# A change to a kernel

A Trainium2 kernel in raw Bass for eight cores. Each change is traced through the code before it is run; then its result is given, and at the end why.

## The inputs

From the reference program:

~~~python
D_MODEL = 1024
BATCH = 16
SEQ = 2048
DEPTH = 2
N_META = 16
POOL_WINDOWS = (2, 4, 8, 16)
POOL_GROUP = 128
POOL_WIDTH = POOL_GROUP * len(POOL_WINDOWS)
N_HEADS = 16
QK_NOPE = 64
QK_ROPE = 32
V_DIM = 64
Q_RANK = 256
KV_RANK = 128
QK_DIM = QK_NOPE + QK_ROPE
ATT_WIDTH = N_HEADS * V_DIM
SM_SCALE = QK_DIM ** -0.5
ROPE_THETA = 10000.0
Q_BLOCK = 128
D_FF = -(-8 * D_MODEL // (3 * 256)) * 256
NORM_EPS = 1e-6
MASK_VALUE = -1e30
IN_SIZES = (POOL_WIDTH, Q_RANK, KV_RANK, QK_ROPE, D_MODEL, D_MODEL)
D_IN = POOL_WIDTH + Q_RANK + KV_RANK + QK_ROPE + 2 * D_MODEL
IN_OFFSETS = (POOL_WIDTH,
              POOL_WIDTH + Q_RANK,
              POOL_WIDTH + Q_RANK + KV_RANK,
              POOL_WIDTH + Q_RANK + KV_RANK + QK_ROPE,
              POOL_WIDTH + Q_RANK + KV_RANK + QK_ROPE + D_MODEL)
kernel_name = "hybrid_pool_mla_gated_block"
def setup_inputs(seed: int = 0) -> dict:
    key = jax.random.key(seed)
    ks = jax.random.split(key, 20)
    def w(k, shape, fan_in):
        return jax.random.normal(k, shape, jnp.float32) * (fan_in ** -0.5)
    def gain(k, shape):
        return 1.0 + 0.05 * jax.random.normal(k, shape, jnp.float32)
    return {
        "x": jax.random.normal(ks[0], (BATCH, SEQ, D_MODEL), jnp.float32),
        "meta_tokens": jax.random.normal(ks[1], (N_META, D_MODEL), jnp.float32),
        "norm_mix_g": gain(ks[2], (DEPTH, D_MODEL)),
        "w_in": w(ks[3], (DEPTH, D_MODEL, D_IN), D_MODEL),
        "pool_w": w(ks[4], (DEPTH, len(POOL_WINDOWS), POOL_GROUP, POOL_GROUP), POOL_GROUP),
        "pool_scale": gain(ks[5], (DEPTH, POOL_WIDTH)),
        "q_norm_g": gain(ks[6], (DEPTH, Q_RANK)),
        "kv_norm_g": gain(ks[7], (DEPTH, KV_RANK)),
        "w_uq": w(ks[8], (DEPTH, Q_RANK, N_HEADS * QK_DIM), Q_RANK),
        "w_ukv": w(ks[9], (DEPTH, KV_RANK, N_HEADS * (QK_NOPE + V_DIM)), KV_RANK),
        "w_pa": w(ks[10], (DEPTH, POOL_WIDTH, D_MODEL), POOL_WIDTH),
        "w_pb": w(ks[11], (DEPTH, ATT_WIDTH, D_MODEL), ATT_WIDTH),
        "w_o": w(ks[12], (DEPTH, D_MODEL, D_MODEL), D_MODEL),
        "norm_ffn_g": gain(ks[13], (DEPTH, D_MODEL)),
        "w_gate": w(ks[14], (DEPTH, D_MODEL, D_FF), D_MODEL),
        "w_up": w(ks[15], (DEPTH, D_MODEL, D_FF), D_MODEL),
        "w_down": w(ks[16], (DEPTH, D_FF, D_MODEL), D_FF),
        "final_norm_g": gain(ks[17], (D_MODEL,)),
    }
~~~

## The kernel

This version passes the check below. Parts that the changes do not touch are left out, as marked.

~~~python
import collections
import numpy as np
from contextlib import ExitStack
import concourse.bass as bass
import concourse.mybir as mybir
from concourse.bass_utils import run_bass_kernel_spmd
F32 = mybir.dt.float32
BF16 = mybir.dt.bfloat16
AF = mybir.ActivationFunctionType
ALU = mybir.AluOpType
D = 1024
KC = 8
NM = 16
SEQ = 2048
L = NM + SEQ
LP = 17 * 128
NS = 2
NCORES = 8
DEPTH = 2
# ... lines 20 to 25 left out
NT_LAYER = 34
TW = 4096
KT = [(128 * i, 128) for i in range(17)]
T512 = [(0, 512), (512, 512), (1024, 512), (1536, 512), (2048, 16)]
QB = [(0, 512), (512, 512), (1024, 512), (1536, 512), (2048, 16)]
VW = 66
BLK = 344
NB = 6
# ... lines 34 to 37 left out
SM_GMIX, SM_GFFN, SM_PSC, SM_QG, SM_KVG, SM_GFIN, SM_N = 0, 8, 16, 20, 22, 23, 31
# ... lines 39 to 41 left out
def blocks_of(t0, n):
    return range(t0 // BLK, (min(t0 + n, L) - 1) // BLK + 1)
PASSES = [(0, (0, 1)), (0, (2, 3, 4)), (1, tuple(range(5))), (2, tuple(range(5))), (3, tuple(range(5)))]
VISITS = [(p, n, hd, qbs) for p, (n, qbs) in enumerate(PASSES) for hd in range(NH)]
def attention_tiles():
    tiles, spans = [], []
    for v, (p, n, hd, qbs) in enumerate(VISITS):
        begin = len(tiles)
        for qb in qbs:
            q0, qn = QB[qb]
            if qn == 16:
                tiles.append((v, qb, None, True, True))
            else:
                nk = (q0 + qn) // 128
                tiles += [(v, qb, ki, ki == 0, ki == nk - 1) for ki in range(nk)]
        spans.append((begin, len(tiles)))
    return tiles, spans
TILES, TILE_SPAN = attention_tiles()
def key_parts(v):
    return (0, 1) if VISITS[v][3] == (0, 1) else (0, 1, 2, 3, 4)
# ... lines 62 to 67 left out
class Plan:
# ... lines 69 to 91 left out
    def count(self):
        self.nth, self.nth_of = {}, {}
        kinds, of = collections.Counter(), collections.Counter()
        for st in self.steps:
            kinds[st[0]] += 1
            of[st[:2]] += 1
            assert st not in self.nth, st
            self.nth[st] = kinds[st[0]]
            self.nth_of[st] = of[st[:2]]
    @staticmethod
    def weight_order():
        order = [(0, TW, ("z", 1, 0, NB - 1, 3)), (3, TW, ("u", 0, 3, 1))]
        for k, (s, l, sp) in enumerate(SPANS):
            base = l * NT_LAYER
            order += [(base + 4 + j, 3072, ("pb", k, j, 1)) for j in range(KC)]
            order += [(base + 12 + i, TW, ("wo", k, 1, 4 * i + 3)) for i in range(2)]
            order += [(base + 14 + i, TW, ("fu", k, 2 * i + 1, 1)) for i in range(FC // 2)]
            order += [(base + 25 + m, FC * 128, ("dn", k, m, 1)) for m in range(KC)]
            if k + 1 < len(SPANS):
                order.append((SPANS[k + 1][1] * NT_LAYER + 3, TW, ("u", k + 1, 3, 1)))
            if l + 1 < DEPTH:
                order.append((base + NT_LAYER, TW, ("z", s, l + 1, 2 * sp + 1, 3)))
        return order
    def place_weights(self):
        ends = [LAT_ENDS, -1, -1]
        self.buffer, self.before, self.turn_of = [0], [None], [1]
# ... lines 118 to 135 left out
    def take(self, idx, name, most=3):
        t = self.taken
        assert self.weights[t][0] == idx, (t, self.weights[t], idx)
        self.taken += 1
        self.ask(t + most)
        assert self.asked > t
        self.tile_of[name] = t
    def emit(self, step):
        assert step not in self.emitted, step
# ... lines 145 to 163 left out
        for cost, st in steps:
# ... lines 165 to 168 left out
        t, cost, st = self.lanes[lane].popleft()
# ... lines 170 to 214 left out
                hold = 0.0
                x = fill[j]
                j += 1
                done_f += x[0]
            x[1]()
            c = x[2] if len(x) > 2 else x[0]
            if c:
                self.passed(c)
    def projections(self, v):
        p, n, hd, qbs = VISITS[v]
# ... lines 225 to 237 stand in the diff
            if i == 1 and len(value_parts(v)) == 1:
                out.append(v_unit(0))
            if i >= 2 and len(value_parts(v)) == 3:
                out.append(v_unit(i - 2))
        return out
    def attention(self, v0, v1, ahead, drain):
        def score(t):
            b = (0, 1, 2, 7)[self.sring % (4 if self.deep else 3)]
            self.sring += 1
            self.in_bank(b, ("score", t))
            self.emit(("score", t))
        def values(t):
            v, qb, ki, first, final = TILES[t]
            hd = VISITS[v][2]
# ... lines 252 to 256 left out
            if final:
                self.emit(("finish", v, qb))
                if hd % 2 == 1:
# ... lines 260 to 269 left out
        def step(t):
            later(t - LAG + 1)
            if t < TILE_SPAN[v1 - 1][1]:
                score(t)
# ... lines 274 to 280 left out
        def tile_cost(t):
            v, qb, ki, first, final = TILES[t]
            return 17 * 27.0 if ki is None else mm_ns(1, 512 - max(0, ki * 128 - QB[qb][0]))
        def value_cost(t):
            v, qb, ki, first, final = TILES[t]
            return 17 * 29.0 if ki is None else 29.0 * (4 - max(0, ki - QB[qb][0] // 128))
        units = []
        for v in range(v0, v1):
            begin, end = TILE_SPAN[v]
# ... lines 290 to 295 left out
            assert not nxt
# ... lines 297 to 311 left out
    def latents(self, s, l, i, split):
# ... lines 313 to 321 left out
        def q_norm():
            if split:
                self.emit(("zsq", s, l, i, 2))
            self.group("qn", s, l, i)
            soon("q", [(590.0, ("cq", s, l, i, j)) for j in range(2)])
        def k_norm():
            self.group("kn", s, l, i)
            soon("k", [(590.0, ("ck", s, l, i)), (2100.0, ("rope", s, l, i))])
# ... lines 330 to 346 left out
    def first_alone(self, count):
        do = self.emit
# ... lines 349 to 369 left out
        do(("wa", 0, 0))
        do(("wa", 1, 1))
# ... lines 372 to 512 left out
    def turn_units(self, k):
        s, l, sp = SPANS[k]
        last = l == DEPTH - 1
        do = self.emit
# ... lines 517 to 535 left out
        u0, t0 = self.latents(s, l + 1, 2 * sp, False)
        u1, t1 = self.latents(s, l + 1, 2 * sp + 1, False)
        return (u[:1] + tile + u[1:3] + nrm[:1] + u[3:4] + nrm[1:] + u[4:] + ready(0) + u0 + t0 + ready(1) + u1 + t1
# ... lines 539 to 566 left out
    def query_blocks(i):
        return [qb for qb, (q0, qn) in enumerate(QB) if q0 < (i + 1) * BLK and q0 + qn > i * BLK]
# ... lines 569 to 617 left out
    def normed(self, e, b):
        return self.nth[("nrm", b, e, KC - 1)]
class Engine:
    def __init__(self, eng):
        self.do = eng
        self.seen = {}
    def wait_ge(self, sem, value):
        if self.seen.get(sem.name, 0) < value:
            self.seen[sem.name] = value
            self.do.wait_ge(sem, value)
def masked(qb, ki):
    return ki is None or ki * 128 >= QB[qb][0]
def build_program():
    nc = bass.Bass("TRN2", target_bir_lowering=False)
    dram = lambda n, s, d, k: nc.dram_tensor(n, s, d, kind=k).ap()
    xT = dram("xT", [NS, D, SEQ], F32, "ExternalInput")
    metaT = dram("metaT", [128, KC * NM], F32, "ExternalInput")
    wst = dram("wst", [DEPTH * NT_LAYER, 128, TW], F32, "ExternalInput")
    smalls_d = dram("smalls", [128, DEPTH * SM_N], F32, "ExternalInput")
    poolw_d = dram("poolw", [DEPTH, 4, 128, 128], F32, "ExternalInput")
    rope_d = dram("rope", [128, L], F32, "ExternalInput")
# ... lines 639 to 642 left out
    nS = dram("nS", [NS * DEPTH, NB, 128, KC * BLK], BF16, "Internal")
    bS = dram("bS", [NS * DEPTH, 128, KC, L], BF16, "Internal")
    fS = dram("fS", [DEPTH, KC, 128, 512], BF16, "Internal")
    P = Plan()
    use, nth, nth_of = P.use, P.nth, P.nth_of
    mask_nth = {}
    for st in P.steps:
        if st[0] == "score" and masked(*TILES[st[1]][1:3]):
            mask_nth[st[1]] = len(mask_nth) + 1
    ffn_order = [st[1:] for st in P.steps if st[0] == "ff"]
# ... lines 653 to 659 stand in the diff
        sems = lambda n, k: [sem("%s%d" % (n, i)) for i in range(k)]
        rope = sbt("rope", [128, L], F32)
        ones = sbt("ones", [128, 128], BF16)
        ident = sbt("ident", [128, 128], BF16)
        meta = sbt("meta", [128, KC * NM], F32)
        meta3 = meta[:, :].rearrange("p (c t) -> p c t", c=KC)
        smalls = sbt("smalls", [128, DEPTH * SM_N], F32)
        invc = sbt("invc", [128, 64], F32)
        WB = [sbt("wb%d" % i, [128, TW], BF16) for i in range(3)]
        WA = [sbt("wa%d" % i, [128, 1536], BF16) for i in range(2)]
        cqn_t = [sbt("cqn%d" % s, [128, 2 * L], BF16) for s in range(NS)]
# ... lines 671 to 677 stand in the diff
        PT = [sbt("pt%d" % i, [128, 512], BF16) for i in range(NPT)]
        rc = [sbt("rc%d" % i, [128, 4], F32) for i in range(2)]
        bp_t = sbt("bp", [128, 17 * 128], BF16)
        bp = bp_t[:, :].rearrange("p (k d) -> p k d", k=17)
        bst = [sbt("bst%d" % i, [128, 512], BF16) for i in range(2)]
        h_t = sbt("h", [128, 2 * KC * BLK], F32)
        h = h_t[:, :].rearrange("p (b c t) -> p b c t", b=2, c=KC)
        hn_t = sbt("hn", [128, 2 * KC * BLK], BF16)
        hn = hn_t[:, :].rearrange("p (b c t) -> p b c t", b=2, c=KC)
        bx_t = sbt("bx", [128, 2 * KC * BLK], BF16)
        bx = bx_t[:, :].rearrange("p (b c t) -> p b c t", b=2, c=KC)
        reg = sbt("act", [128, FC * SPAN], BF16)
# ... lines 690 to 696 left out
        U = reg[:, 32 * BLK:32 * BLK + 4 * UW].rearrange("p (g t) -> p g t", g=4)
        halo = sbt("halo", [128, 64], BF16)
        halo3 = halo[:, :].rearrange("p (g t) -> p g t", g=4)
        wsl = sbt("wsl", [128, 4], F32)
        nx_t = sbt("nx", [128, 2 * KC * BLK], BF16)
        nx = nx_t[:, :].rearrange("p (b c t) -> p b c t", b=2, c=KC)
        rstd = [sbt("rstd%d" % i, [128, BLK], F32) for i in range(2)]
        eab = [sbt("eab%d" % i, [128, 2 * BLK], F32) for i in range(2)]
        sg = [sbt("sg%d" % i, [128, BLK], F32) for i in range(2)]
        zb_t = sbt("zb", [128, 4 * BLK], F32)
        zb = zb_t[:, :].rearrange("p (c t) -> p c t", c=4)
# ... lines 708 to 715 stand in the diff
        h_in, hn_in, bx_in, x_in = sems("h_in", 2), sems("hn_in", 2), sems("bx_in", 2), sems("x_in", 4)
        meta_in, smalls_in, rope_in = sem("meta_in"), sem("smalls_in"), sem("rope_in")
        invc_in, ident_in, poolw_in = sem("invc_in"), sem("ident_in"), sems("poolw_in", DEPTH)
        wpa_in, fold_scaled, fold_stored = sems("wpa_in", DEPTH), sem("fold_scaled"), sems("fold_stored", DEPTH)
        n_stored, h_stored, b_stored = sems("n_stored", 2), sems("h_stored", 2), sems("b_stored", 2)
        init_done, meta_done, kr_done, rc_done = sem("init_done"), sem("meta_done"), sem("kr_done"), sem("rc_done")
        nrm_done, cq_done, ck_done = sem("nrm_done"), sem("cq_done"), sem("ck_done")
        rt_done, rope_done = sem("rt_done"), sem("rope_done")
        halo_done, scan_done, fix_done, pool_done = sem("halo_done"), sem("scan_done"), sem("fix_done"), sem("pool_done")
        merged_done = sem("merged_done")
# ... lines 726 to 729 left out
        def full(name):
            b, u = use[name]
            return ps_full[b], u
        def out(name):
            b, u = use[name]
            return ps_out[b], u
# ... lines 736 to 748 left out
        def q_done(s, l, t0, w):
            return cq_done, nth[("cq", s, l, blocks_of(t0, w)[-1], 1)]
        def kv_done(s, l, t0, w):
            return ck_done, nth[("ck", s, l, blocks_of(t0, w)[-1])]
# ... lines 753 to 758 left out
        def _(eng):
            pe = Engine(eng)
            def chain(o, pairs):
                for i, (a, c) in enumerate(pairs):
                    ins = pe.do.matmul(o, a, c, start=i == 0, stop=i == len(pairs) - 1)
                return ins
            for st in P.steps:
                kind = st[0]
                if st in use:
                    bank, turn = use[st]
                    ps = PS[bank]
                    pe.wait_ge(ps_out[bank], turn - 1)
                if kind in "qkv":
                    _, v, i = st
# ... lines 773 to 816 stand in the diff
                    t = st[1]
                    v, qb, ki, first, final = TILES[t]
                    f = v % 2
                    q0, qn = QB[qb]
                    bank, turn = use[("pv", v, qb)]
                    pt = PT[t % NPT]
                    if first:
                        pe.wait_ge(ps_out[bank], turn - 1)
                    if masked(qb, ki):
                        pe.wait_ge(mask_done, mask_nth[t])
                    else:
                        pe.wait_ge(*out(("score", t)))
                    if ki is None:
                        pe.wait_ge(*out(("v", v, 2)))
                        for i in range(17):
                            kn = KT[i][1]
                            ins = pe.do.matmul(PS[bank][0:16, 0:65], pt[0:kn, i * 16:(i + 1) * 16], Vh[f][0:kn, i, 0:65],
                                               start=i == 0, stop=i == 16)
                    else:
                        if ki % 8 == 0:
                            pe.wait_ge(*out(("v", v, ki // 8)))
                        s0 = max(0, ki - q0 // 128)
                        for u in range(s0, 4):
                            ins = pe.do.matmul(PS[bank][:, u * 65:(u + 1) * 65], pt[:, (u - s0) * 128:(u - s0 + 1) * 128],
                                               Vh[f][:, ki, 0:65], start=first and u == s0, stop=final and u == 3)
                    if final:
                        ins.then_inc(ps_full[bank], 1)
                elif kind == "turn":
# ... lines 845 to 847 left out
                    if qb == 4:
                        ins = pe.do.matmul(ps[:, 0:16], bp[0:16, 16, :], ident[0:16, 0:16], start=True, stop=True)
                    else:
                        for u in range(4):
                            ins = pe.do.matmul(ps[:, u * 128:(u + 1) * 128], bp[:, qb * 4 + u, :], ident[:, :],
                                               start=True, stop=True)
                    ins.then_inc(ps_full[bank], 1)
                elif kind == "sum":
                    _, e, b = st
                    pe.wait_ge(init_done, 1)
                    pe.wait_ge(sq_done, nth[("sq", b, e, KC - 1)])
                    chain(ps[:, :BLK], [(ones[:, :], nx[:, b, m, :]) for m in range(KC)]).then_inc(ps_full[bank], 1)
                elif kind == "z":
# ... lines 861 to 865 left out
                    chain(ps[:, :BLK], [(wv[:, c, j * 128:(j + 1) * 128], nx[:, i % 2, c, :])
                                        for c in range(KC)]).then_inc(ps_full[bank], 1)
                elif kind == "qn":
                    _, s, l, i = st
                    if ("zsq", s, l, i, 1) in nth:
                        pe.wait_ge(zsq_done, nth[("zsq", s, l, i, 1)])
# ... lines 872 to 874 left out
                    chain(ps[:, :BLK], [(ones[:, :], sqq[0][:, :]), (ones[:, :], sqq[1][:, :])]).then_inc(ps_full[bank], 1)
                elif kind == "kn":
                    _, s, l, i = st
                    if ("zsq", s, l, i, 2) in nth:
                        pe.wait_ge(zsq_done, nth[("zsq", s, l, i, 2)])
                    else:
                        pe.wait_ge(*out(("z", s, l, i, 2)))
                    chain(ps[:, :BLK], [(ones[:, :], sqq[2][:, :])]).then_inc(ps_full[bank], 1)
                elif kind == "u":
# ... lines 884 to 888 left out
                    chain(ps[:, :BLK], [(wv[:, c, g * 128:(g + 1) * 128], hn[:, b, c, :])
                                        for c in range(KC)]).then_inc(ps_full[bank], 1)
                elif kind == "fold":
# ... lines 892 to 894 left out
                    chain(ps[:, :], [(poolw[:, l, g, :], wpa[l][:, g, half * 512:(half + 1) * 512])]).then_inc(ps_full[bank], 1)
                elif kind in ("ga", "gb", "pa", "pb"):
# ... lines 897 to 899 left out
                    if kind in ("ga", "gb"):
                        wv = wt[:, 0:2048].rearrange("p (w k c) -> p w k c", w=2, k=8)[:, 0 if kind == "ga" else 1]
                        pe.wait_ge(hn_in[b], 16 * nth_of[("ld_n", b, k)])
                        ins = chain(ps[:, :BLK], [(wv[:, c, :], hn[:, b, c, :]) for c in range(8)])
                    elif kind == "pa":
                        wv = wt[:, 3072:3584].rearrange("p (k c) -> p k c", k=4)
                        pe.wait_ge(pool_done, nth[("pool", k, 3)])
                        ins = chain(ps[:, :BLK], [(wv[:, c, :], yT[:, c, b * BLK:(b + 1) * BLK]) for c in range(4)])
                    else:
                        wv = wt[:, 2048:3072].rearrange("p (k c) -> p k c", k=8)
                        pe.wait_ge(bx_in[b], 16 * nth_of[("ld_b", b, k)])
                        ins = chain(ps[:, :BLK], [(wv[:, c, :], bx[:, b, c, :]) for c in range(8)])
                    ins.then_inc(ps_full[bank], 1)
                elif kind == "wo":
# ... lines 914 to 917 left out
                    pe.wait_ge(merged_done, nth[("pb", k, KC - 1, b)])
                    chain(ps[:, :BLK], [(wv[:, c, m % 4 * 128:(m % 4 + 1) * 128], merged[:, c, b * BLK:(b + 1) * BLK])
                                        for c in range(KC)]).then_inc(ps_full[bank], 1)
                elif kind in ("fg", "fu"):
# ... lines 922 to 926 left out
                    chain(ps[:, :BLK], [(wv[:, i, :], hn[:, b, i, :]) for i in range(KC)]).then_inc(ps_full[bank], 1)
                elif kind == "dn":
# ... lines 929 to 933 left out
                    chain(ps[:, :BLK], [(wv[:, c, :], actT[:, c, b * BLK:(b + 1) * BLK])
                                        for c in range(FC)]).then_inc(ps_full[bank], 1)
        @block.scalar
        def _(eng):
            act = Engine(eng)
            stored = [0, 0]
            def fn(o, i, f, **kw):
                return act.do.activation(out=o, in_=i, func=f, **kw)
            for st in P.steps:
# ... lines 943 to 945 left out
                    ps = PS[bank]
                if kind == "st_n":
                    stored[st[1]] += 1
                elif kind == "score":
                    t = st[1]
                    v, qb, ki, first, final = TILES[t]
                    cols = 272 if ki is None else QB[qb][1] - max(0, ki * 128 - QB[qb][0])
                    act.wait_ge(*full(st))
                    fn(PT[t % NPT][:, :cols], ps[:, :cols], AF.Exp, scale=SM_SCALE).then_inc(ps_out[bank], 1)
                elif kind == "k" and on_act(st):
# ... lines 956 to 962 stand in the diff
                    act.wait_ge(*full(st))
                    fn(Vh[v % 2][:, 8 * i:8 * i + cnt, 0:64], ps[:, :cnt * 64].rearrange("p (k d) -> p k d", k=cnt),
                       AF.Copy).then_inc(ps_out[bank], 1)
                elif kind == "turn" and on_act(st):
                    _, r, v, qb = st
                    qn = QB[qb][1]
                    act.wait_ge(b_stored[r], 16 * (nth_of[st] - 1))
                    act.wait_ge(*full(st))
                    fn(bst[r][:, :qn], ps[:, :qn], AF.Copy).then_inc(ps_out[bank], 1)
                elif kind == "sq":
# ... lines 973 to 977 left out
                    else:
# ... lines 979 to 984 left out
                            act.wait_ge(h_in[b], 16 * nth_of[("ld_m", b, s, i)])
                        if i >= 2:
                            act.wait_ge(*full(("z", s, 0, i - 2, 3)))
                        elif s == 1:
                            act.wait_ge(*full(("z", 0, 0, NB - 2 + i, 3)))
                    act.wait_ge(n_stored[b], 16 * stored[b])
                    fn(nx[:, b, m, :], h[:, b, m, :], AF.Square).then_inc(sq_done, 1)
                elif kind in ("sum", "qn", "kn"):
                    if kind == "sum":
                        r, n, done = rstd[st[2]], D, rstd_done
# ... lines 995 to 1000 stand in the diff
                elif kind == "z":
                    _, s, l, i, j = st
                    if j < 3 and ("zsq", s, l, i, 0) not in nth:
                        act.wait_ge(*((cq_done, nth[("cq", s, l, i, 0)] - 1) if j < 2 else (ck_done, nth[("ck", s, l, i)] - 1)))
                        act.wait_ge(*full(st))
                        fn(zb[:, j, :], ps[:, :BLK], AF.Copy)
                        fn(sqq[j][:, :], ps[:, :BLK], AF.Square).then_inc(ps_out[bank], 1)
                elif kind == "zsq":
                    _, s, l, i, j = st
                    act.wait_ge(*out(("z", s, l, i, j)))
                    fn(sqq[j][:, :], zb[:, j, :], AF.Square).then_inc(zsq_done, 1)
                elif kind == "u":
                    _, k, g, b = st
                    if k:
                        act.wait_ge(pool_done, nth[("pool", k - 1, g)])
                    act.wait_ge(*full(st))
                    lo = 16 + b * BLK
                    fn(U[:, g, lo:lo + BLK], ps[:, :BLK], AF.Copy).then_inc(ps_out[bank], 1)
                elif kind in ("ga", "gb"):
                    _, k, j, b = st
                    s, l, sp = SPANS[k]
                    if j:
                        act.wait_ge(merged_done, nth[("pb", k, j - 1, b)])
                    else:
                        if k:
                            act.wait_ge(merged_done, nth[("pb", k - 1, KC - 1, b)])
                        if b == 0 and wsum_of(k) == 1:
                            act.wait_ge(pool_done, nth[("pool", k, 3)])
                    act.wait_ge(*full(st))
                    o = 0 if kind == "ga" else BLK
                    fn(eab[b][:, o:o + BLK], ps[:, :BLK], AF.Tanh, scale=0.5).then_inc(ps_out[bank], 1)
                elif kind == "ft":
                    _, k, c, b = st
                    z = nth[("ff", k, c, b)] - 1
                    if z >= 2:
                        act.wait_ge(*out(("fu",) + ffn_order[z - 2]))
                    act.wait_ge(*full(("fg", k, c, b)))
                    fn(sg[z % 2][:, :], PS[use[("fg", k, c, b)][0]][:, :BLK], AF.Tanh, scale=0.5).then_inc(ft_done, 1)
        @block.vector
        def _(eng):
            dve = Engine(eng)
            def tt(o, a, c, op):
                return dve.do.tensor_tensor(out=o, in0=a, in1=c, op=op)
            def stt(o, a, s, c, op0, op1):
                return dve.do.scalar_tensor_tensor(out=o, in0=a, scalar=s, in1=c, op0=op0, op1=op1)
# ... lines 1046 to 1054 stand in the diff
                kind = st[0]
                if st in use:
                    bank, turn = use[st]
                    ps = PS[bank]
                if kind == "ld_x":
                    c = st[1]
                    dve.wait_ge(meta_in, 16)
                    copy(h[:, 0, c:c + 2, 0:NM], meta3[:, c:c + 2, :]).then_inc(meta_done, 1)
                elif kind == "meta":
                    _, b, k = st
                    if k == "lat":
                        dve.wait_ge(nrm_done, P.normed(("mix", 0, NB - 2), 0))
                    else:
                        dve.wait_ge(*h_loaded(k, 0))
                    copy(h[:, 0, :, 0:NM], meta3).then_inc(meta_done, 1)
                elif kind == "kr":
                    v = st[1]
                    p, n, hd, qbs = VISITS[v]
# ... lines 1073 to 1081 stand in the diff
                    dve.wait_ge(rope_in, 16)
                    dve.wait_ge(*full(st))
                    copy(QhT[v % 2][0:64, t0:t0 + w], ps[0:64, :w])
                    tt(QhT[v % 2][64:128, t0:t0 + w], ps[64:128, :w], rope[64:128, t0:t0 + w],
                       ALU.mult).then_inc(ps_out[bank], 1)
                elif kind == "k" and not on_act(st):
# ... lines 1088 to 1094 stand in the diff
                    dve.wait_ge(*full(st))
                    copy(Vh[v % 2][:, 8 * i:8 * i + cnt, 0:64],
                         ps[:, :cnt * 64].rearrange("p (k d) -> p k d", k=cnt)).then_inc(ps_out[bank], 1)
                elif kind == "turn" and not on_act(st):
                    _, r, v, qb = st
                    qn = QB[qb][1]
                    dve.wait_ge(b_stored[r], 16 * (nth_of[st] - 1))
                    dve.wait_ge(*full(st))
                    copy(bst[r][:, :qn], ps[:, :qn]).then_inc(ps_out[bank], 1)
                elif kind == "finish":
# ... lines 1105 to 1108 left out
                    dve.wait_ge(*full(("pv", v, qb)))
                    if qb == 4:
                        dve.do.reciprocal(out=rc[r][0:16, 0:1], in_=PS[bank][0:16, 64:65]).then_inc(rc_done, 1)
                        dve.wait_ge(rc_done, nth[st])
                        ins = dve.do.tensor_scalar(out=bp[0:16, 16, o:o + 64], in0=PS[bank][0:16, 0:64],
                                                   scalar1=rc[r][0:16, 0:1], scalar2=None, op0=ALU.mult)
                    else:
                        v = PS[bank][:, 0:260].rearrange("p (u d) -> p u d", u=4)
                        dve.do.reciprocal(out=rc[r][:, :], in_=v[:, :, 64]).then_inc(rc_done, 1)
                        dve.wait_ge(rc_done, nth[st])
                        ins = tt(bp[:, qb * 4:qb * 4 + 4, o:o + 64], v[:, :, 0:64],
                                 rc[r][:, :].unsqueeze(2).broadcast_to([128, 4, 64]), ALU.mult)
                    ins.then_inc(ps_out[bank], 1)
                elif kind == "nrm":
                    _, b, e, c = st
                    if e[0] == "mix":
                        dst, g = nx, sm(0, SM_GMIX + c)
                    elif e[0] == "ffn":
                        dst, g = hn, sm(SPANS[e[1]][1], SM_GFFN + c)
                    else:
                        l = SPANS[e[1]][1]
                        dst, g = (h, sm(l, SM_GFIN + c)) if l == DEPTH - 1 else (nx, sm(l + 1, SM_GMIX + c))
                    dve.wait_ge(smalls_in, 16)
                    dve.wait_ge(rstd_done, nth[("sum", e, b)])
                    stt(dst[:, b, c, :], h[:, b, c, :], g, rstd[b][:, :], ALU.mult, ALU.mult).then_inc(nrm_done, 1)
                elif kind == "z":
                    _, s, l, i, j = st
                    if j == 3:
                        dve.wait_ge(*full(st))
                        copy(zb[0:64, 3, :], ps[0:64, :BLK]).then_inc(ps_out[bank], 1)
                    elif ("zsq", s, l, i, 0) in nth:
                        dve.wait_ge(*full(st))
                        copy(zb[:, j, :], ps[:, :BLK]).then_inc(ps_out[bank], 1)
                elif kind == "cq":
                    _, s, l, i, j = st
                    dve.wait_ge(rq_done, nth[("qn", s, l, i)])
                    stt(cqn[s][:, j, i * BLK:(i + 1) * BLK], zb[:, j, :], sm(l, SM_QG + j), rq[:, :],
                        ALU.mult, ALU.mult).then_inc(cq_done, 1)
                elif kind == "ck":
                    _, s, l, i = st
                    dve.wait_ge(rk_done, nth[("kn", s, l, i)])
                    stt(ckvn[s][:, i * BLK:(i + 1) * BLK], zb[:, 2, :], sm(l, SM_KVG), rk[:, :],
                        ALU.mult, ALU.mult).then_inc(ck_done, 1)
                elif kind == "rope":
                    _, s, l, i = st
                    t0 = i * BLK
                    dve.wait_ge(rope_in, 16)
                    dve.wait_ge(*out(("z", s, l, i, 3)))
                    tt(rt[0], zb[0:32, 3, :], rope[0:32, t0:t0 + BLK], ALU.mult)
                    tt(rt[1], zb[32:64, 3, :], rope[32:64, t0:t0 + BLK], ALU.mult).then_inc(rt_done, 1)
                    dve.wait_ge(rt_done, nth[st])
                    tt(kr[64 * s:64 * s + 32, t0:t0 + BLK], rt[0], rt[1], ALU.add)
                    tt(kr[64 * s + 32:64 * s + 64, t0:t0 + BLK], rt[0], rt[1], ALU.add).then_inc(rope_done, 1)
                elif kind == "halo":
                    k = st[1]
                    if k:
                        dve.wait_ge(*full(("dn", k - 1, KC - 1, 1)))
                    if SPANS[k][2] == 0:
                        for g in range(4):
                            dve.do.memset(U[:, g, 0:16], 0.0)
                        dve.do.memset(wsl[:, :], 0.0).then_inc(halo_done, 1)
                    else:
                        for g in range(4):
                            ins = copy(U[:, g, 0:16], halo3[:, g, :])
                        ins.then_inc(halo_done, 1)
                elif kind == "scan":
# ... lines 1175 to 1177 left out
                    dve.wait_ge(pool_done, nth[("pool", k, g)] - 1)
# ... lines 1179 to 1182 left out
                elif kind == "pool":
                    _, k, g = st
                    ws, wnd = wsum[wsum_of(k)], POOL_W[g]
                    dve.wait_ge(scan_done, nth[("scan", k, g)])
                    copy(wsl[:, g:g + 1], ws[:, SPAN - 1:SPAN])
# ... lines 1188 to 1191 left out
                    copy(halo3[:, g, :], U[:, g, UW - 16:UW])
                    stt(yT[:, g, :], ws, 1.0 / wnd, U[:, g, 16:UW], ALU.mult, ALU.subtract).then_inc(pool_done, 1)
                elif kind == "fold_w":
# ... lines 1195 to 1197 left out
                    for g in range(4):
                        ins = dve.do.tensor_scalar(out=poolw[:, l, g, :], in0=poolw[:, l, g, :], scalar1=sm(l, SM_PSC + g),
                                                   scalar2=None, op0=ALU.mult)
                    ins.then_inc(fold_scaled, 1)
                elif kind == "fold":
                    _, l, g, half = st
                    dve.wait_ge(*full(st))
                    copy(folded[l][:, 4 * half:4 * half + 4, g, :],
                         ps[:, :].rearrange("p (j n) -> p j n", j=4)).then_inc(ps_out[bank], 1)
                elif kind == "pa":
                    _, k, j, b = st
                    dve.wait_ge(*out(("ga", k, j, b)))
                    dve.wait_ge(*full(st))
                    stt(eab[b][:, 0:BLK], eab[b][:, 0:BLK], 1.0, ps[:, :BLK], ALU.add, ALU.mult).then_inc(ps_out[bank], 1)
                elif kind == "pb":
                    _, k, j, b = st
                    dve.wait_ge(*out(("gb", k, j, b)))
                    dve.wait_ge(*full(st))
                    stt(eab[b][:, BLK:], eab[b][:, BLK:], 1.0, ps[:, :BLK], ALU.add, ALU.mult).then_inc(ps_out[bank], 1)
# ... lines 1217 to 1221 left out
                elif kind == "wo":
                    _, k, b, m = st
                    dve.wait_ge(*h_loaded(k, b))
                    if ("meta", 0, k) in nth:
                        dve.wait_ge(meta_done, 4 + nth[("meta", 0, k)])
                    dve.wait_ge(*full(st))
                    stt(h[:, b, m, :], ps[:, :BLK], 0.5, h[:, b, m, :], ALU.mult, ALU.add).then_inc(ps_out[bank], 1)
                elif kind == "fp":
                    _, k, c, b = st
                    z = nth[("ff", k, c, b)] - 1
                    bank, turn = use[("fg", k, c, b)]
                    dve.wait_ge(ft_done, nth[("ft", k, c, b)])
                    stt(sg[z % 2][:, :], sg[z % 2][:, :], 1.0, PS[bank][:, :BLK], ALU.add, ALU.mult).then_inc(ps_out[bank], 1)
                elif kind == "ff":
                    _, k, c, b = st
                    z = nth[st] - 1
                    bank, turn = use[("fu", k, c, b)]
                    dve.wait_ge(*full(("fu", k, c, b)))
                    dve.wait_ge(*out(("fg", k, c, b)))
                    tt(actT[:, c, b * BLK:(b + 1) * BLK], sg[z % 2][:, :], PS[bank][:, :BLK],
                       ALU.mult).then_inc(ps_out[bank], 1)
                elif kind == "dn":
                    _, k, m, b = st
                    dve.wait_ge(*full(st))
                    stt(h[:, b, m, :], ps[:, :BLK], 0.5, h[:, b, m, :], ALU.mult, ALU.add).then_inc(ps_out[bank], 1)
        @block.gpsimd
        def _(eng):
            pool = Engine(eng)
            for st in P.steps:
# ... lines 1251 to 1253 left out
                elif kind == "w":
                    _, i, t = st
                    idx, w, _ = P.weights[t]
                    if P.before[t] is not None:
                        pool.wait_ge(*full(P.weights[P.before[t]][2]))
                    pool.do.dma_start(out=WB[i][:, :w], in_=wst[idx, :, :w]).then_inc(w_in[i], 16)
# ... lines 1260 to 1263 left out
                elif kind == "wa":
                    _, i, g = st
                    p, n, hd, qbs = VISITS[4 * g]
# ... lines 1267 to 1269 left out
                    elif g >= 2:
                        pool.wait_ge(*full(final_projection(4 * (g - 2) + 3)))
                    t = g % 4
                    pool.do.dma_start(out=WA[i][:, :], in_=wst[l * NT_LAYER + 1 + t // 2, :, t % 2 * 1536:(t % 2 + 1) * 1536]
# ... lines 1274 to 1276 left out
                elif kind == "fold_ld":
                    for l in range(DEPTH):
                        pool.do.dma_start(out=poolw[:, l], in_=poolw_d[l].rearrange("g d c -> d g c")).then_inc(poolw_in[l], 16)
                    for l in range(DEPTH):
                        pool.do.dma_start(out=(hn_t, bx_t)[l][:, 0:TW], in_=wst[l * NT_LAYER + 33]).then_inc(wpa_in[l], 16)
                elif kind == "score":
                    t = st[1]
                    v, qb, ki, first, final = TILES[t]
                    if masked(qb, ki):
                        m0, mw = (256, 16) if ki is None else (0, 128)
                        ap = PT[t % NPT][:, m0:m0 + mw]
                        pool.wait_ge(*out(st))
                        pool.do.affine_select(out=ap, in_=ap, pattern=[[1, mw]], compare_op=ALU.is_ge, fill=0.0, base=0,
                                              channel_multiplier=-1).then_inc(mask_done, 1)
        @block.sync
        def _(eng):
            sp_ = Engine(eng)
            def load_x(b, s, i):
                lo, hi = block_cols(i)
                xs = xT[s].rearrange("(c p) t -> p c t", p=128)
                return sp_.do.dma_start(out=h[:, b, :, lo - i * BLK:], in_=xs[:, :, lo - NM:hi - NM])
            sp_.do.dma_start(out=meta[:, :], in_=metaT).then_inc(meta_in, 16)
            for st in P.steps:
                kind = st[0]
                if kind == "consts":
                    if st[1] == 0:
                        sp_.do.dma_start(out=smalls[:, :], in_=smalls_d).then_inc(smalls_in, 16)
                    elif st[1] == 1:
                        sp_.do.dma_start(out=rope[:, :], in_=rope_d).then_inc(rope_in, 16)
# ... lines 1306 to 1328 left out
                elif kind == "ld_n":
# ... lines 1330 to 1332 left out
                    if k:
                        sp_.wait_ge(*full(("fu", k - 1, FC - 1, b)))
                    else:
                        sp_.wait_ge(*full(("fold", 0, 3, 1)))
                    sp_.do.dma_start(out=hn_t[:, b * KC * BLK:(b + 1) * KC * BLK], in_=nS[l * NS + s, 2 * sp + b]).then_inc(hn_in[b], 16)
                elif kind == "ld_b":
# ... lines 1339 to 1344 left out
                    if k:
                        sp_.wait_ge(*full(("pb", k - 1, KC - 1, b)))
                    else:
                        sp_.wait_ge(*full(("fold", 1, 3, 1)))
# ... lines 1349 to 1358 left out
                elif kind == "st_o":
# ... lines 1360 to 1362 left out
                    lo, hi = block_cols(i)
                    os_ = outT[s].rearrange("(c p) t -> p c t", p=128)
                    sp_.wait_ge(nrm_done, P.normed(("out", k, b), b))
                    sp_.do.dma_start(out=os_[:, :, lo - NM:hi - NM], in_=h[:, b, :, lo - i * BLK:]).then_inc(h_stored[b], 16)
# ... lines 1367 to 1371 left out
                elif kind == "turn":
                    _, r, v, qb = st
                    n, c = VISITS[v][1], VISITS[v][2] // 2
                    q0, qn = QB[qb]
                    sp_.wait_ge(*out(st))
                    sp_.do.dma_start(out=bS[n, :, c, q0:q0 + qn], in_=bst[r][:, :qn]).then_inc(b_stored[r], 16)
# ... lines 1378 to 1380 left out
def _ktile(W, cols):
    K = W.shape[0]
    kc = K // 128
    return W[:, cols].reshape(kc, 128, len(cols)).transpose(1, 0, 2).reshape(128, kc * len(cols))
def _pack_weights(w_in, w_uq, w_ukv, w_pa, w_pb, w_o, w_gate, w_up, w_down):
    wst = np.zeros((DEPTH * NT_LAYER, 128, TW), np.float32)
    ar = np.arange
    for l in range(DEPTH):
        base = l * NT_LAYER
        kr = 896 + ar(32)
        kr_sw = 896 + (ar(32) + 16) % 32
        lat_cols = np.concatenate([512 + ar(256), 768 + ar(128), kr, kr_sw])
        wlat = np.zeros((D, 512), np.float32)
        wlat[:, :448] = w_in[l][:, lat_cols]
        wst[base + 0, :, :] = _ktile(wlat, ar(512))
        for t in range(2):
# ... lines 1397 to 1406 stand in the diff
            wst[base + 4 + j, :, 0:1024] = _ktile(w_in[l], 928 + c)
            wst[base + 4 + j, :, 1024:2048] = _ktile(w_in[l], 1952 + c)
            wst[base + 4 + j, :, 2048:3072] = _ktile(w_pb[l], c)
        wst[base + 33, :, :] = _ktile(w_pa[l], ar(1024))
        for half in range(2):
            wst[base + 12 + half] = _ktile(w_o[l], half * 512 + ar(512))
        for i in range(FC // 2):
            for cc in range(2):
                c = (2 * i + cc) * 128 + ar(128)
                wst[base + 14 + i, :, (2 * cc) * 1024:(2 * cc + 1) * 1024] = _ktile(w_gate[l], c)
                wst[base + 14 + i, :, (2 * cc + 1) * 1024:(2 * cc + 2) * 1024] = _ktile(w_up[l], c)
        for m in range(8):
            wst[base + 25 + m, :, :FC * 128] = _ktile(w_down[l], m * 128 + ar(128))
    return wst
def _consts():
    inv = (1.0 / (np.float32(10000.0) ** (np.arange(0, 32, 2, dtype=np.float32) / np.float32(32)))).astype(np.float32)
    ang = (np.arange(L, dtype=np.float32)[:, None] * inv[None, :]).astype(np.float32)
# ... lines 1424 to 1427 left out
    rope = np.concatenate([cos2, sin2, cos2, sin2], 0).astype(np.float32)
# ... lines 1429 to 1431 left out
    return rope, invc
_CACHE = {}
def kernel(x, meta_tokens, norm_mix_g, w_in, pool_w, pool_scale, q_norm_g, kv_norm_g, w_uq, w_ukv,
# ... lines 1435 to 1440 left out
    wst = _pack_weights(f(w_in), f(w_uq), f(w_ukv), f(w_pa), f(w_pb), f(w_o), f(w_gate), f(w_up), f(w_down))
# ... lines 1442 to 1451 left out
    rope, invc = _consts()
# ... lines 1453 to 1455 left out
    for c in range(NCORES):
        xs = np.ascontiguousarray(x[NS * c:NS * (c + 1)].transpose(0, 2, 1))
        in_maps.append({"xT": xs, "metaT": metaT, "wst": wst, "smalls": smalls, "poolw": poolw,
                        "rope": rope, "invc": invc, "ident": np.eye(128, dtype=np.float32)})
# ... lines 1460 to 1464 left out
~~~

## The check

Each version is built for the chip and then run in the instruction-level simulator with its race detector on. The run must end, and the outputs must be finite and agree with the reference within bounds. A version can fail by a data race, a semaphore race, a deadlock, NaN or inf, wrong values, a read of memory that it has not written, or a refusal by the build. The simulator fills memory that was never written with NaN and refuses most reads of bytes that still belong to an earlier tile.

## Change 1, to the kernel above

~~~diff
--- before.py
+++ after.py
@@ -225,13 +225,13 @@
         def begin():
             if v % 4 == 0 and v and v // 4 + 1 < len(VISITS) // 4:
                 self.emit(("wa", (v // 4 + 1) % 2, v // 4 + 1))
-            if hd < 2:
+            if hd < 3:
                 self.emit(("kr", v))
         def v_unit(vg):
             return (8 * 29.0 if vg < 2 else 29.0, lambda: self.group("v", v, vg))
         out = [(0.0, begin)]
         for i, (t0, w) in enumerate(T512):
-            if i in key_parts(v):
+            if v % 2 == 0 and i in key_parts(v):
                 out.append((mm_ns(1, w), lambda i=i: self.group("k", v, i)))
             if i in qbs:
                 out.append((mm_ns(2, w), lambda i=i: self.group("q", v, i)))
@@ -653,7 +653,8 @@
     order = {st: i for i, st in enumerate(P.steps)}
     for v in range(2, len(VISITS)):
         assert order[("values", TILE_SPAN[v - 2][1] - 1)] < order[("v", v, 0)]
-        assert order[("score", TILE_SPAN[v - 2][1] - 1)] < order[("k", v, 0)]
+        if v % 2 == 0:
+            assert order[("score", TILE_SPAN[v - 2][1] - 1)] < order[("k", v, 0)]
     with ExitStack() as st_:
         sbt = lambda n, s, d: st_.enter_context(nc.sbuf_tensor("sb_" + n, s, d))
         sem = lambda n: st_.enter_context(nc.semaphore(n))
@@ -671,7 +672,7 @@
         cqn = [t[:, :].rearrange("p (c t) -> p c t", c=2) for t in cqn_t]
         ckvn = [sbt("ckvn%d" % s, [128, LP], BF16) for s in range(NS)]
         kr = sbt("kr", [128, L], BF16)
-        KhT = [sbt("kh%d" % i, [128, LP], BF16) for i in range(2)]
+        KhT = [sbt("kh%d" % i, [128, LP], BF16) for i in range(3)]
         QhT = [sbt("qh%d" % i, [128, L], BF16) for i in range(2)]
         Vh_t = [sbt("vh%d" % i, [128, 17 * VW], BF16) for i in range(2)]
         Vh = [t[:, :].rearrange("p (k d) -> p k d", k=17) for t in Vh_t]
@@ -708,8 +709,7 @@
         wsum = [zb_t[:, 0:SPAN], eab[0][:, :]]
         sqq = [sbt("sqq%d" % i, [128, BLK], BF16) for i in range(3)]
         rq, rk = sg
-        rt_t = sbt("rt", [32, 2 * BLK], F32)
-        rt = [rt_t[:, i * BLK:(i + 1) * BLK] for i in range(2)]
+        rt = [zb[0:32, 3, :], rq[0:32, :]]
         PS = [st_.enter_context(nc.psum_tensor("ps%d" % i, [128, 512], F32)) for i in range(8)]
         ps_full, ps_out = sems("ps_full", 8), sems("ps_out", 8)
         w_in, wa_in = sems("w_in", 3), sems("wa_in", 2)
@@ -773,44 +773,44 @@
                     p, n, hd, qbs = VISITS[v]
                     s, l = attn(n)
                     g = v // 4
-                    wa, off = WA[g % 2], hd % 4 * 384
+                    wa, pair, odd = WA[g % 2], hd % 4 // 2 * 768, hd % 2
                     pe.wait_ge(wa_in[g % 2], 16 * (g // 2 + 1))
                 if kind == "q":
                     t0, w = T512[i]
                     pe.wait_ge(*q_done(s, l, t0, w))
-                    chain(ps[:, :w], [(wa[:, off + c * 128:off + (c + 1) * 128], cqn[s][:, c, t0:t0 + w])
+                    chain(ps[:, :w], [(wa[:, pair + odd * 256 + c * 128:pair + odd * 256 + (c + 1) * 128], cqn[s][:, c, t0:t0 + w])
                                       for c in range(2)]).then_inc(ps_full[bank], 1)
                 elif kind == "k":
                     t0, w = T512[i]
                     pe.wait_ge(*kv_done(s, l, t0, w))
-                    chain(ps[:, :w], [(wa[:, off + 256:off + 384], ckvn[s][:, t0:t0 + w])]).then_inc(ps_full[bank], 1)
+                    chain(ps[:, :w], [(wa[:, pair + 512:pair + 640], ckvn[s][:, t0:t0 + w])]).then_inc(ps_full[bank], 1)
                 elif kind == "v":
                     kts = KT[8 * i:8 * i + 8]
                     pe.wait_ge(init_done, 1)
                     pe.wait_ge(*kv_done(s, l, kts[0][0], len(kts) * 128))
                     for j, (k0, kn) in enumerate(kts):
-                        ins = pe.do.matmul(ps[:kn, j * 64:(j + 1) * 64], ckvn[s][:, k0:k0 + kn], wa[:, off + 320:off + 384],
+                        ins = pe.do.matmul(ps[:kn, j * 64:(j + 1) * 64], ckvn[s][:, k0:k0 + kn], wa[:, pair + 640 + odd * 64:pair + 704 + odd * 64],
                                            start=True, stop=True)
                     ins.then_inc(ps_full[bank], 1)
                 elif kind == "score":
                     v, qb, ki, first, final = TILES[st[1]]
-                    f = v % 2
+                    f, f3 = v % 2, v % 3
                     q0, qn = QB[qb]
                     if ("kr", v) in nth:
                         pe.wait_ge(kr_done, nth[("kr", v)])
                     if first:
                         pe.wait_ge(*out(("q", v, qb)))
                     if ki is None:
-                        pe.wait_ge(*out(("k", v, 4)))
+                        pe.wait_ge(*out(("k", v - v % 2, 4)))
                         for i in range(17):
-                            ins = pe.do.matmul(ps[:, i * 16:(i + 1) * 16], KhT[f][:, i * 128:(i + 1) * 128],
+                            ins = pe.do.matmul(ps[:, i * 16:(i + 1) * 16], KhT[f3][:, i * 128:(i + 1) * 128],
                                                QhT[f][:, q0:q0 + 16], start=True, stop=True)
                     else:
                         if ki % 4 == 0:
-                            pe.wait_ge(*out(("k", v, ki // 4)))
+                            pe.wait_ge(*out(("k", v - v % 2, ki // 4)))
                         k0 = ki * 128
                         c0 = max(0, k0 - q0)
-                        ins = pe.do.matmul(ps[:, :qn - c0], KhT[f][:, k0:k0 + 128], QhT[f][:, q0 + c0:q0 + qn],
+                        ins = pe.do.matmul(ps[:, :qn - c0], KhT[f3][:, k0:k0 + 128], QhT[f][:, q0 + c0:q0 + qn],
                                            start=True, stop=True)
                     ins.then_inc(ps_full[bank], 1)
                 elif kind == "values":
@@ -956,7 +956,8 @@
                     _, v, i = st
                     t0, w = T512[i]
                     act.wait_ge(*full(st))
-                    fn(KhT[v % 2][0:64, t0:t0 + w], ps[0:64, :w], AF.Copy).then_inc(ps_out[bank], 1)
+                    fn(KhT[v % 3][0:64, t0:t0 + w], ps[0:64, :w], AF.Copy)
+                    fn(KhT[(v + 1) % 3][0:64, t0:t0 + w], ps[64:128, :w], AF.Copy).then_inc(ps_out[bank], 1)
                 elif kind == "v" and on_act(st):
                     _, v, i = st
                     cnt = len(KT[8 * i:8 * i + 8])
@@ -995,6 +996,8 @@
                     else:
                         r, n, done = (rq, 256, rq_done) if kind == "qn" else (rk, 128, rk_done)
                     act.wait_ge(*full(st))
+                    if kind == "qn":
+                        act.wait_ge(rope_done, nth[("rope",) + st[1:]] - 1)
                     fn(r[:, :], ps[:, :BLK], AF.Ln, scale=1.0 / n, bias=EPS).then_inc(ps_out[bank], 1)
                     act.wait_ge(*out(st))
                     fn(r[:, :], r[:, :], AF.Exp, scale=-0.5).then_inc(done, 1)
@@ -1046,9 +1049,10 @@
             def copy(o, a):
                 return dve.do.tensor_copy(out=o, in_=a)
             dve.do.memset(ones[:, :], 1.0)
+            for i in range(3):
+                dve.do.memset(KhT[i][:, L:LP], 0.0)
             for i in range(2):
                 dve.do.memset(Vh[i][:, :, 64:VW], 1.0)
-                dve.do.memset(KhT[i][:, L:LP], 0.0)
                 ins = dve.do.memset(ckvn[i][:, L:LP], 0.0)
             ins.then_inc(init_done, 1)
             for st in P.steps:
@@ -1073,9 +1077,9 @@
                     s, l = attn(n)
                     lo, hi = (0, 3 * BLK) if p == 0 else (3 * BLK, L) if p == 1 else (0, L)
                     if p > 1:
-                        dve.wait_ge(*full(("score", TILE_SPAN[v - 2][1] - 1)))
+                        dve.wait_ge(*full(("score", TILE_SPAN[v - 3][1] - 1)))
                     dve.wait_ge(rope_done, nth[("rope", s, l, (hi - 1) // BLK)])
-                    copy(KhT[v % 2][64:128, lo:hi], kr[64 * s:64 * s + 64, lo:hi]).then_inc(kr_done, 1)
+                    copy(KhT[v % 3][64:128, lo:hi], kr[64 * s:64 * s + 64, lo:hi]).then_inc(kr_done, 1)
                 elif kind == "q":
                     _, v, i = st
                     t0, w = T512[i]
@@ -1088,7 +1092,8 @@
                     _, v, i = st
                     t0, w = T512[i]
                     dve.wait_ge(*full(st))
-                    copy(KhT[v % 2][0:64, t0:t0 + w], ps[0:64, :w]).then_inc(ps_out[bank], 1)
+                    copy(KhT[v % 3][0:64, t0:t0 + w], ps[0:64, :w])
+                    copy(KhT[(v + 1) % 3][0:64, t0:t0 + w], ps[64:128, :w]).then_inc(ps_out[bank], 1)
                 elif kind == "v" and not on_act(st):
                     _, v, i = st
                     cnt = len(KT[8 * i:8 * i + 8])
@@ -1397,10 +1402,10 @@
             for hh in range(8):
                 h = t * 8 + hh
                 qc = np.concatenate([h * 96 + ar(64), h * 96 + 64 + ar(32), h * 96 + 64 + (ar(32) + 16) % 32])
-                o = hh * 384
-                wst[base + 1 + t, :, o:o + 256] = _ktile(w_uq[l], qc)
-                wst[base + 1 + t, :, o + 256:o + 320] = w_ukv[l][:, h * 128 + ar(64)]
-                wst[base + 1 + t, :, o + 320:o + 384] = w_ukv[l][:, h * 128 + 64 + ar(64)]
+                o, odd = hh // 2 * 768, hh % 2
+                wst[base + 1 + t, :, o + odd * 256:o + odd * 256 + 256] = _ktile(w_uq[l], qc)
+                wst[base + 1 + t, :, o + 512 + odd * 64:o + 576 + odd * 64] = w_ukv[l][:, h * 128 + ar(64)]
+                wst[base + 1 + t, :, o + 640 + odd * 64:o + 704 + odd * 64] = w_ukv[l][:, h * 128 + 64 + ar(64)]
         wst[base + 3, :, :] = _ktile(w_in[l], ar(512))
         for j in range(8):
             c = j * 128 + ar(128)
~~~

### Trace

1. Hunks in order.
- `begin`: `kr` is emitted for hd 0, 1, 2. Group "k" is emitted on even v only.
- Build asserts: the "k" assert runs on even v only.
- `KhT`: three buffers of [128, LP] BF16.
- `rt`: the own tile is gone; the views are `zb[0:32, 3, :]` and `rq[0:32, :]`, where rq = sg[0].
- TensorE: WA offsets become pair-wise, `KhT[f3]` is used, and the k waits use `v - v % 2`.
- ScalarE and VectorE "k": two copies into `v % 3` and `(v + 1) % 3`, one increment.
- ScalarE "qn": a new wait on `rope_done`.
- VectorE init: three KhT pads. `kr` waits on visit v-3 and writes `KhT[v % 3]`.
- `_pack_weights`: pair layout of 768 columns.

2. Weight layout. For hh = 5: o = 2*768 = 1536, odd = 1. Query lies at 1792..2048, K at 2112..2176, V at 2240..2304. WA tile g holds four heads, 1536 columns from `t % 2 * 1536`, so hd 5 has pair = 5%4//2*768 = 0 within the second half. The reads are q at 256..512, k at 512..640 (both heads), v at 704..768. Host and chip agree. For hd 7, pair = 768 and v ends at 1536, the end of the tile. The K output has even-head rows in 0:64 and odd-head rows in 64:128, as the two copies expect.

3. Buffer rotation for K. Is a buffer overwritten while a score still reads it? k(v), v even, writes v%3 (last read by v-3) and (v+1)%3 (last read by v-2). Visit v-1 reads the third. At v = 2: buffers 2 and 0, with visit 1 on buffer 1. At v = 32: buffers 2 and 0, old readers 29 and 30, visit 31 on buffer 1. The kept assert puts the last score of v-2 before k(v,0). The copies wait `full(st)` of the k matmul, and the Trainium skill's TensorE page states that matmuls complete in program order. This closes.

4. Readers of K. Score of odd v waits `out(("k", v - 1, ki // 4))`. The increment sits on the second copy, and both copies are on one engine, whose queue the skill calls strict FIFO. Pass 0 has parts 0 and 1 only, and its tiles reach ki = 7, so k part 1 is the highest asked. Later passes ask for 0..3 and, for ki None, 4, all emitted by the even visit. v = 16p + hd, so v and hd have equal parity. No key is missing in the printed lines. `final_projection` is left out; the printed order of `projections` ends each visit with a v unit, and it is not altered.

5. Rope rows 64:128. Three kr copies per pass cover three buffers. Pass 0: v = 0, 1, 2 give 0, 1, 2, columns 0:1032. Pass 1: v = 16, 17, 18 give 1, 2, 0, columns 1032:2064; pass 0 scores read below column 1024, so no wait is needed there. Pass 2: v = 32, 33, 34 give 2, 0, 1, waiting on scores of 29, 30, 31, the true last readers. v = 35 reuses buffer 2, filled by kr(32), and TensorE has already waited for it. Could the wait deadlock? kr(34) belongs to projections(34), next to attention of visit 33, after the scores of 31. It closes. The pads `KhT[i][:, L:LP]` of all three precede the memset that increments `init_done`.

6. rt in `zb`. The first multiply is in place over zb[0:32, 3]; the second reads zb[32:64, 3], other partitions, and writes rq[0:32]. `rt_done` is waited before the add. The two inputs of each instruction start in the same quadrant (0/0, 32/32, 0/0), so the quadrant hazard does not arise. wsum[0] covers zb columns 0:688, chunks 0 and 1, not chunk 3. The next writer of chunk 3 is the DVE z copy, behind the adds in the queue.

7. rt in `rq`. Three orders are needed.
- Ln of the next qn after rope's last read: the new wait `rope_done, nth[("rope",) + st[1:]] - 1` counts all earlier ropes. The key matches the emitted ("rope", s, l, i); for the first it is 0 and is skipped.
- rope(i) after cq(i, 0..1), which read rq. Both are on VectorE, so step order decides; cq waits `rq_done`, which also puts rope's write after Exp. `q_norm` queues cq before `k_norm` queues ck then rope. The lane code is left out. rope has ck before it in its lane and starts after another matmul group, so cq first is what the printed costs suggest (two of 590 against 590 plus 2100).
- One way to a deadlock would be cq(i+1) ahead of rope(i) on VectorE. The zb chunk 3 reuse already needs rope(i) ahead of z(i+1, 3), so this is not suggested either.

8. rq as sg[0]. The FFN tanh writes sg[0] after `full(fg)`, which rests on hn normalised by VectorE later in its queue than the latents. rope's write follows the last `ff` on VectorE. No new race is seen, provided rope is emitted with its block.

9. Legality and space. The new copies read PSUM partitions 64:128 and write SBUF 0:64 on ScalarE and VectorE, with 64 lanes each; the skill gives no rule against different start partitions for input and output. Space: +4352 - 2752 = +1600 bytes per partition. The printed tiles sum to 206112 bytes after the change, apart from PT at NPT*1024; NPT is left out. Against about 208 KiB, NPT up to 6 fits. The removal of rt fits a deliberate budget, but the total cannot be closed.

10. Weighing. The riskiest new access is rope's write of rq[0:32]; it is held by the cq steps ahead of it on VectorE and by the new `rope_done` wait before Ln. The K rotation closes by the v-2 assert and the v-3 wait. Left open are lane order (race or wrong values) and the space total (build refusal). Nothing printed leads to a failure, so the forecast is a pass.

Verdict before the run: it passes the check (chance of passing: 77 in 100).

### Result

The version failed with a data race.

~~~text
RaceCondition: Single-core race (core 0)
WRITE(sb_sg0) without proper synchronization with prior op READ(sb_sg0) which is DVE instruction #31, but this WRITE is only synchronized with DVE instructions through #21.
Prior Instruction I-56496 : DVE TensorScalarPtr out=[dt.bfloat16@sb_cqn0_set+2064:[[4128, 128], [1, 344]]] in=[dt.float32@sb_zb_set+344:[[1376, 128], [1, 344]], dt.float32@sb_smalls_set+21:[[62, 128], [1, 1]], dt.float32@sb_sg0_set:[[344, 128], [1, 344]]] op0=AluOpType.mult reverse0=False op1=AluOpType.mult reverse1=False apply_transpose=False is_tensor_scalar_addr=False is_scalar_tensor_tensor=True is_tensor_tensor_scan=False negate_second_output=False  update:S[cq_done]++1
Current Instruction I-56502 : DVE TensorTensor out=[dt.float32@sb_sg0_set:[[344, 32], [1, 344]]] in=[dt.float32@sb_zb_set+45064:[[1376, 32], [1, 344]], dt.float32@sb_rope_set+66048:[[2064, 32], [1, 344]]] op=AluOpType.mult  update:S[rt_done]++1
~~~

## Trying a fix

The prior read is `cq` for s 0, block 0, j 1, the last reader of `rq` (`sg[0]`). The current write is rope's second multiply into `rt[1] = rq[0:32, :]`. The former is DVE #31, and the latter holds completions only through #21. Step 7 of the trace let VectorE step order decide, but queue order does not prove completion; the change's `rt` views set this off. Rope must wait for `cq_done` at this block's j 1 count; right before the multiplies, this also covers every block. The same slip exists at `zb[0:32, 3, :]`: the adds now read it after `rt_done`, and the next `z` copy with j 3 overwrites it on the same engine. That copy needs the preceding `rope_done` count.

~~~diff
--- before.py
+++ after.py
@@ -1141,4 +1141,5 @@
                     if j == 3:
                         dve.wait_ge(*full(st))
+                        dve.wait_ge(rope_done, nth[("rope", s, l, i)] - 1)
                         copy(zb[0:64, 3, :], ps[0:64, :BLK]).then_inc(ps_out[bank], 1)
                     elif ("zsq", s, l, i, 0) in nth:
@@ -1160,4 +1161,5 @@
                     dve.wait_ge(rope_in, 16)
                     dve.wait_ge(*out(("z", s, l, i, 3)))
+                    dve.wait_ge(cq_done, nth[("cq", s, l, i, 1)])
                     tt(rt[0], zb[0:32, 3, :], rope[0:32, t0:t0 + BLK], ALU.mult)
                     tt(rt[1], zb[32:64, 3, :], rope[32:64, t0:t0 + BLK], ALU.mult).then_inc(rt_done, 1)
~~~

Both waits are on increments that the same engine issues earlier, so the read of `rq` and the adds' read of `zb` are complete before either is overwritten. No tile or semaphore is added. A wait would deadlock only if left-out lane code put `cq` after its rope, or a `z` copy before the preceding rope; either would already give wrong values. The order of the last rope against the FFN's tanh into `sg[0]` remains the main risk. Chance of passing: 84 in 100.

The patched version passed the check.

The run confirms both waits together and reports no race, deadlock or wrong value; the patched version was not run on a chip. The `cq_done` wait cures the reported fault. The `rope_done` wait before the `z` copy was not tested alone, so its need is not proven. The aliased `rt` and the three `KhT` buffers stay. What the forecast says of lane order guesses at left-out code.

## Why change 1 failed

The rule is that on VectorE a position later in the same queue does not order a write after a read; the message applies it to two DVE ops, and between them a wait or an explicit drain is needed that shows the read complete. Before the change `rt_t` was a tile of its own, so no rope op wrote `rq`, and the adds did not read `zb`.

On a chip the harm is unclear. The Vector page of the Trainium skill describes a DRAIN before the next op and measures stale same-engine reads after writes; this case is a write after a read.

The trace in hindsight. Step 7 went wrong: "Both are on VectorE, so step order decides". Queue position was taken as order, though the Vector page already denies that a DRAIN makes a same-engine read-after-write safe. The code showed the need too: the rope branch puts `dve.wait_ge(rt_done, nth[st])` between two DVE ops, and no wait in that branch names `cq_done`. The step spent itself on lane order instead.

Step 6 repeats the assumption: "behind the adds in the queue" closes the rewrite of `zb` chunk 3, where the patched version adds a `rope_done` wait that no run tested alone. Step 8's "later in its queue than the latents" and "rope's write follows the last `ff` on VectorE" are argued from queue place as well, but neither is shown false: some of the waits that could order them stand in left-out lines, and the run of the patched version reports no race there. Step 10 names the right access, rope's write of `rq[0:32]`, as the riskiest, but then counts it as "held by the cq steps ahead of it on VectorE", which carries the same false step into the verdict.

Step 9's printed sum leaves out PT and any tile that the left-out lines may hold, so the figure is only a lower bound. The failing version was already built and simulated up to the race, and the patched version, which keeps these buffers, passes; that answers the space doubt.

To carry over. When scratch is aliased onto a buffer that another op of the same Vector queue reads, look for a semaphore wait between that read and the new write; in this check, place in the queue is not accepted as order.
